# A change to a kernel

A Trainium2 kernel in raw Bass. Each change is traced through the code before it is run; then its result is given, and at the end why.

## The inputs

From the reference program:

~~~python
D_MODEL = 1024
BATCH = 1
SEQ = 256
DEPTH = 1
HEAD_DIM = 64
N_HEADS_TOTAL = D_MODEL // HEAD_DIM
N_HEADS_MOBA = N_HEADS_TOTAL // 2
N_HEADS_SWA = N_HEADS_TOTAL - N_HEADS_MOBA
N_KV_SWA = 2
GQA_GROUP = N_HEADS_SWA // N_KV_SWA
MIX_WIDTH = N_HEADS_TOTAL * HEAD_DIM
MOBA_BLOCK = 256
MOBA_TOPK = 3
MOBA_QCHUNK = 16
SWA_WINDOW = 128
N_BUCKETS = 32
MAX_DISTANCE = 128
D_FF = 4 * D_MODEL
EPS = 1e-6
W_A = N_HEADS_MOBA * HEAD_DIM
W_QB = N_HEADS_SWA * HEAD_DIM
W_KVB = N_KV_SWA * HEAD_DIM
D_IN = 3 * W_A + W_QB + 2 * W_KVB
MIX_WIDTH_2 = 256
CONV_K = 3
GMLP_GROUPS = 4
GMLP_CHUNK = 128
SB_HEADS = MIX_WIDTH_2 // HEAD_DIM
FOX_HEADS = MIX_WIDTH_2 // HEAD_DIM
Q_BLOCK = 128
N_BRANCH = 4
FFN_HIDDEN = -(-8 * D_MODEL // (3 * 256)) * 256
IN_SPLIT_SIZES = (MIX_WIDTH_2, MIX_WIDTH_2, MIX_WIDTH_2, 2 * MIX_WIDTH_2, MIX_WIDTH_2, MIX_WIDTH_2, MIX_WIDTH_2,
                  MIX_WIDTH_2, MIX_WIDTH_2, MIX_WIDTH_2, FOX_HEADS, N_BRANCH * D_MODEL)
def setup_inputs(seed=0):
    out = dict(first_inputs(seed))
    for name, value in second_inputs(seed + 1).items():
        if name != "x":
            out[name + "_2"] = value
    return out
def setup_inputs(seed=0):
    import zlib
    import numpy as np
    out = dict(_drawn_inputs(seed))
    spreads = {}
    factors = {'sinks': 6.327,
     'b1': 5.465,
     'b2': 8.0,
     'gmlp_ln_g_2': 6.344,
     'gmlp_ln_b_2': 26.21,
     'fox_q_norm_g_2': 8.0,
     'fox_k_norm_g_2': 8.0,
     'b_spatial_2': 3.483,
     'norm_ffn_g_2': 3.115}
    for name, (base, spread) in spreads.items():
        noise = np.random.default_rng([zlib.crc32(name.encode()), seed]).standard_normal(out[name].shape)
        drawn = base * np.exp(spread * noise) if base else spread * noise
        out[name] = __import__('jax').numpy.asarray(drawn.astype(out[name].dtype))
    for name, factor in factors.items():
        out[name] = (out[name] * factor).astype(out[name].dtype)
    return out
~~~

## The kernel

This version passes the check below. Parts that the changes do not touch are left out, as marked.

~~~python
import numpy as np
import concourse.bass as bass
from concourse import mybir
from contextlib import ExitStack
P = 128
ROWS = 256
RT = ROWS // P
D = 1024
KT = D // P
HD = 64
SCALE = HD ** -0.5
EPS = 1e-6
NEG = -1e30
BIG = 3e38
N_HEADS = 16
N_MOBA = 8
N_KV = 2
WINDOW = 128
N_BUCKETS = 32
MAX_DISTANCE = 128
W_A = N_MOBA * HD
W_KV = N_KV * HD
D_IN = 3 * W_A + (N_HEADS - N_MOBA) * HD + 2 * W_KV
D_FF = 4 * D
MIX = 256
FF2 = 2816
N_BRANCH = 4
UNIT = 1024
RING = 4
FIRST_RING = 6
AHEAD = 3
DIST = 384
WMASK_ROW = 64
COPIES = 16
AUG = 36
C_CB, C_CC, C_CX, C_UV = 0, MIX, 2 * MIX, 3 * MIX
C_SBQ, C_SBK, C_SBV = 5 * MIX, 6 * MIX, 7 * MIX
C_FXQ, C_FXK, C_FXV, C_F = 8 * MIX, 9 * MIX, 10 * MIX, 11 * MIX
C_GATE = C_F + 4
V_N0, V_N2, V_C, V_EARLY = 0, 8, 16, 24
V_B1, V_NMIX, V_NFFN, V_CONV, V_GQ, V_GK, V_BSP, V_ROWS = 24, 56, 64, 72, 78, 79, 80, 84
C_SH1, C_SC1, C_G1, C_SH2, C_SC2, C_G2 = range(6)
M_SH1, M_SC1, M_SH2, M_SC2 = 0, 8, 16, 24
U_PROJ1 = 0
U_OUT1 = U_PROJ1 + D_IN // P
U_UP1 = U_OUT1 + KT
U_DOWN1 = U_UP1 + D_FF // P
U_PROJ2 = U_DOWN1 + D_FF // P
U_GB = U_PROJ2 + 22
U_OUT2 = U_GB + N_BRANCH * (KT + 2)
U_UP2 = U_OUT2 + KT
U_DOWN2 = U_UP2 + 2 * FF2 // P
U_END = U_DOWN2 + FF2 // P
ADA_FIRST = 2 * KT
ADA_UNITS = 5 * KT
def ada_after(u):
    return {5: 1, 6: 1, 7: 1, 8: 1, 9: 1, 10: 1, 11: 1, 12: 1, 13: 1, 14: 1, 15: 1, 16: 1, 17: 2, 18: 2, 19: 2, 20: 3, 21: 3}.get(u, 0)
def ada_units_after(u):
    first = ADA_FIRST + sum(ada_after(v) for v in range(u))
    return list(range(first, first + ada_after(u)))
def first_stream():
    order = [("ada", i) for i in range(ADA_FIRST)]
    i = ADA_FIRST
    for u in range(U_UP1):
        order.append(("w", u))
        order += [("ada", i + j) for j in range(ada_after(u))]
        i += ada_after(u)
    assert i == ADA_UNITS
    return order
BIAS_AFTER = [5, 17]
STREAM = first_stream()
PLACE = {item: place for place, item in enumerate(STREAM)}
def raw_place(u):
    if u < U_UP1:
        place = PLACE[("w", u)]
        return place % FIRST_RING, place // FIRST_RING + 1
    return u % RING, (u - U_UP1) // RING + 1
PROJ_SLOTS = {0: [12, 13], 1: [14], 2: [15, 16], 3: [17]}
OUT_SLOT = 5
SPLIT_SLOTS = {0: [15, 16], 1: [17], 2: [18], 4: [19], 6: [20], 8: [21], 10: [22], 12: [23], 14: [24], 16: [25], 17: [26]}
# ... lines 81 to 84 left out
N_IN1, N_Y1, N_FF1, N_Y2, N_MIX, N_FF2 = range(6)
RSTD_ORDER = [(N_IN1, 0), (N_IN1, 1), (N_Y1, 0), (N_FF1, 0), (N_Y1, 1), (N_FF1, 1),
              (N_Y2, 0), (N_MIX, 0), (N_Y2, 1), (N_MIX, 1), (N_FF2, 0), (N_FF2, 1)]
SQUARE_ORDER = [(n, r) for n in (N_IN1, N_FF1, N_MIX, N_FF2) for r in range(RT)]
X_PROJ1, X_UP1, X_PROJ2, X_OUT2, X_UP2 = range(5)
X_COUNT = RT * KT
PE_STEPS = {
# ... lines 92 to 97 left out
ACT_STEPS = {
# ... lines 99 to 102 left out
DVE_STEPS = {
# ... lines 104 to 108 left out
def steps_at(table, i):
    return [item for item, unit in table.items() if unit == i]
def build_program(nc, a):
    f32, f32r = mybir.dt.float32, mybir.dt.float32r
    ACT = mybir.ActivationFunctionType
    ALU = mybir.AluOpType
    AX = mybir.AxisListType
# ... lines 116 to 130 left out
    bias_dram = nc.dram_tensor("bias_by_distance", [N_HEADS, COPIES, DIST], f32, kind="Internal").ap()
    ctx = ExitStack()
    with ctx:
        def sb(name, shape, dt=f32, scope=ctx):
            return scope.enter_context(nc.sbuf_tensor(name, shape, dt))
        def sem(name):
            return ctx.enter_context(nc.semaphore(name))
# ... lines 138 to 141 left out
        xT = sb("xT", [P, KT, 2 * ROWS], f32r)
        x_eps = sb("x_rows", [P, RT, D + 16])[:, :, 0:D + 1]
        x = x_eps[:, :, 0:D]
        xr = sb("rows_tmp", [P, RT, D])
# ... lines 146 to 151 left out
        vT = sb("vT", [P, V_ROWS])
# ... lines 153 to 156 left out
        G1 = sb("G1", [P, D])
# ... lines 158 to 182 left out
        rstd = sb("rstd", [P, 6, RT])
# ... lines 184 to 228 left out
        acc = [ctx.enter_context(nc.psum_tensor(f"acc{i}", [P, 512], f32)) for i in range(4)]
        aux = [ctx.enter_context(nc.psum_tensor(f"aux{i}", [P, 512], f32)) for i in range(4)]
        first_full = [sem(f"first_full{i}") for i in range(FIRST_RING)]
        raw_full = [sem(f"raw_full{i}") for i in range(RING)]
        rounded, split_ready, unit_done, rows_ready = sem("rounded"), sem("split_ready"), sem("unit_done"), sem("rows_ready")
# ... lines 234 to 238 left out
        vec2_loaded, gain_loaded = sem("vec2_loaded"), sem("gain_loaded")
# ... lines 240 to 246 left out
        ss_ready, rstd_ready, normed, resid = sem("ss_ready"), sem("rstd_ready"), sem("normed"), sem("resid")
        nt_ready, tmpT_done, xT_ready = sem("nt_ready"), sem("tmpT_done"), sem("xT_ready")
# ... lines 249 to 269 left out
        dve_step, pool_step = sem("dve_step"), sem("pool_step")
        out_ready, out_done = sem("out_ready"), sem("out_done")
        block = ctx.enter_context(nc.Block())
        def slot_of(u):
            return u % RING
        def raw_slot(r):
            return raw[:, r, :] if r < RING else raw_more[:, r - RING, :]
        def col_src(w, col):
            return w[:, :, col:col + P]
        def proj1_col(k):
            if k < 8:
                return k * P
            if 12 <= k < 16:
                return 3 * W_A + (k - 12) * P
            return 3 * W_A + 512 + (k - 16) * P
# ... lines 285 to 290 left out
        def _(sp):
            def full(k):
                return raw_full[k % RING]
            def slot8(k):
                return raw[:, k % RING, :].rearrange("p (t n) -> p t n", t=KT)
            def slot2(k):
                return raw[:, k % RING, :].rearrange("p (t n) -> p t n", t=2)
            def slot_free(place):
                if place >= FIRST_RING:
                    kind, i = STREAM[place - FIRST_RING]
                    sp.wait_ge(ada_used if kind == "ada" else split_ready, i + 1)
            def free(u):
                sp.wait_ge(split_ready, u - RING + 1)
            for place, (kind, k) in enumerate(STREAM):
# ... lines 305 to 330 left out
                if (kind, k) == ("w", U_OUT1):
                    sp.dma_start(G1[:, :], norm_gains[1].partition_broadcast(P)).then_inc(gain_loaded, 16)
                if (kind, k) == ("w", U_UP1 - 1):
                    for dst, src in [
# ... lines 335 to 341 left out
                        sp.dma_start(dst, src).then_inc(late_loaded, 16)
                    sp.wait_ge(g2_used, 1)
                    sp.dma_start(G2[0:1, :], a["b_ada"][:, D * C_G2:]).then_inc(g2_full, 16)
            sp.wait_ge(ada_used, ADA_UNITS)
            with sp.Fori(0, D_FF // P // RING) as i:
                for k in range(RING):
                    free(U_UP1 + RING * i + k)
                    sp.dma_start(slot8(U_UP1 + k), w1[:, :, bass.ds(RING * P * i + P * k, P)]).then_inc(full(U_UP1 + k), 16)
            sp.dma_start(xr[:, 1, :], norm_gains[3].partition_broadcast(P)).then_inc(gain2_loaded, 16)
            with sp.Fori(0, D_FF // P // RING) as i:
                for k in range(RING):
                    free(U_DOWN1 + RING * i + k)
                    sp.dma_start(raw[:, slot_of(U_DOWN1 + k), :], w2[bass.ds(RING * P * i + P * k, P), :])\
                        .then_inc(full(U_DOWN1 + k), 16)
            for k, (form, col, g) in enumerate(PROJ2):
                free(U_PROJ2 + k)
                if form == "narrow":
                    sp.dma_start(slot2(U_PROJ2 + k), w_in2[:, 2 * g:2 * g + 2, col:col + 512]).then_inc(full(U_PROJ2 + k), 16)
                else:
                    sp.dma_start(slot8(U_PROJ2 + k), col_src(w_in2, col)).then_inc(full(U_PROJ2 + k), 16)
            for n in range(N_BRANCH):
                u0 = U_GB + n * (KT + 2)
                for k in range(KT + 2):
                    free(u0 + k)
                    if k < KT:
                        src = w_in2_rows[P * k:P * (k + 1), C_GATE + D * n:C_GATE + D * (n + 1)]
                    else:
                        src = w_branch[n, P * (k - KT):P * (k - KT + 1), :]
                    sp.dma_start(raw[:, slot_of(u0 + k), :], src).then_inc(full(u0 + k), 16)
            for k in range(KT):
                free(U_OUT2 + k)
                sp.dma_start(raw[:, slot_of(U_OUT2 + k), :], w_out2[P * k:P * (k + 1), :]).then_inc(full(U_OUT2 + k), 16)
            with sp.Fori(0, FF2 // P // 2) as i:
                for k in range(RING):
                    free(U_UP2 + RING * i + k)
                    sp.dma_start(slot8(U_UP2 + k), w_up2[:, :, bass.ds(2 * P * i + FF2 * (k % 2) + P * (k // 2), P)])\
                        .then_inc(full(U_UP2 + k), 16)
            for k in range(FF2 // P):
                free(U_DOWN2 + k)
# ... lines 381 to 387 left out
        def _(pool):
            steps = [0]
            def link(ins):
                steps[0] += 1
                ins.then_inc(pool_step, 1)
                pool.wait_ge(pool_step, steps[0])
            def rsqrt(out, tmp, in_, scale, n, done):
                link(nc.gpsimd.tensor_scalar(tmp, in_, scale, EPS, ALU.mult, ALU.add))
                nc.gpsimd.tensor_tensor(out, tmp, mhalf[:, 0:n], ALU.pow).then_inc(done, 1)
# ... lines 397 to 423 left out
            def norm_rstd(n, r):
                mean = ss[:, n, r, 0:1]
                if n in (N_Y1, N_Y2):
                    mean = ms[:, n, r:r + 1]
                    squared = 4 * (N_Y1, N_Y2).index(n) + 2 * r
                    pool.wait_ge(bank_squared, squared + 1)
                    link(nc.gpsimd.tensor_scalar(mean, ss[:, n, r, 0:1], 1.0, EPS, ALU.mult, ALU.add))
                    pool.wait_ge(bank_squared, squared + 2)
                    link(nc.gpsimd.tensor_tensor(mean, mean, ss[:, n, r, 1:2], ALU.add))
                else:
                    pool.wait_ge(ss_ready, SQUARE_ORDER.index((n, r)) + 1)
                nc.gpsimd.tensor_tensor(rstd[:, n, r:r + 1], mean, mhalf[:, 0:1], ALU.pow).then_inc(rstd_ready, 1)
# ... lines 436 to 477 left out
        def _(act):
            A = nc.scalar.activation
            def round_unit(full, raw_unit, wait_full, wait_free, s):
                act.wait_ge(full, wait_full)
                if wait_free is not None:
                    act.wait_ge(unit_done, wait_free)
                A(wh[:, s, :], raw_unit, ACT.Copy).then_inc(rounded, 1)
            def round_static(u):
                if u < U_END:
                    r, count = raw_place(u)
                    full = (first_full if u < U_UP1 else raw_full)[r]
                    round_unit(full, raw_slot(r), 16 * count, u - RING + 1 if u >= RING else None, slot_of(u))
            def round_looped(u0, i, k):
                s, count = raw_place(u0 + k)
                round_unit(raw_full[s], raw_slot(s), 16 * count + 16 * i, u0 + k - RING + 1 + RING * i, s)
            junk = [t[:, 0:D + 1] for t in (act_all, val_all)]
            def square_rows(n, r):
                A(junk[r if n == N_IN1 else 1], x_eps[:, r, :], ACT.Square, scale=D ** -0.5, accum_out=ss[:, n, r, 0:1]).then_inc(ss_ready, 1)
            def square_banks(n, r, rows, u_last):
                for c in range(2):
                    g = 2 * r + c
                    if g < 3:
                        act.wait_ge(rows_ready, 3 * rows + g + 1)
                    else:
                        act.wait_ge(unit_done, u_last + 1)
                    A(junk[0][:, 512 * c:512 * (c + 1)], acc[g][:, :], ACT.Square, scale=D ** -0.5, accum_out=ss[:, n, r, c:c + 1])\
                        .then_inc(bank_squared, 1)
            def from_transposed(t, r, kts, scale, bias=None):
                for kt in kts:
                    if kt % 4 == 0:
                        act.wait_ge(nt_ready, 4 * t + 2 * r + kt // 4 + 1)
                    if kt >= 4:
                        act.wait_ge(xT_ready, X_COUNT * t + (4 if r == 0 else KT + 2 * ((kt - 4) // 2 + 1)))
                    elif t > 0:
                        act.wait_ge(xT_ready, X_COUNT * t)
                    src = aux[2 * r + kt // 4][:, P * (kt % 4):P * (kt % 4 + 1)]
                    kw = {} if bias is None else {"bias": bias[:, kt:kt + 1]}
                    A(tmpT[:, kt % 4, P * r:P * (r + 1)], src, ACT.Identity, scale=scale[:, kt:kt + 1], **kw).then_inc(tmpT_done, 1)
            def from_transposed_plain(t, r):
                for half in range(2):
                    act.wait_ge(nt_ready, 4 * t + 2 * r + half + 1)
                    act.wait_ge(xT_ready, X_COUNT * t + (KT * r + 4 if half else 0))
                    A(tmpT[:, :, P * r:P * (r + 1)], aux[2 * r + half][:, :].rearrange("p (t n) -> p t n", t=4), ACT.Copy)\
                        .then_inc(tmpT_done, 4)
            def from_transposed_both(t, scale, bias, units):
                for kt in range(KT):
                    if kt % 2 == 0:
                        act.wait_ge(nt_ready, 4 * t + kt // 2 + 1)
                    if kt >= 4:
                        act.wait_ge(xT_ready, X_COUNT * t + 4 * ((kt - 4) // 2 + 1))
                    A(tmpT[:, kt % 4, :], aux[kt // 2][:, ROWS * (kt % 2):ROWS * (kt % 2) + ROWS], ACT.Identity,
                      scale=scale[:, kt:kt + 1], bias=bias[:, kt:kt + 1]).then_inc(tmpT_done, 2)
                    if kt in units:
                        round_static(units[kt])
# ... lines 532 to 535 left out
            act.wait_ge(vec_ready, 1)
            A(cT[:, :], vT[:, V_C:V_C + KT], ACT.Silu).then_inc(c_ready, 1)
            act.wait_ge(ada_zeroed2, 3)
            act.dma_start(ada_sum[0:1, 2 * D:], a["b_ada"][:, 2 * D:5 * D]).then_inc(ada_bias2, 16)
            act.wait_ge(relw_made, 2)
            for dst, src in [
                (relw[0:N_BUCKETS, :], a["rel_bias"]),
                (onehot[:, :], a["bucket_onehot"]),
                (sinks[:, :], a["sinks"][0].partition_broadcast(P)),
            ]:
                act.dma_start(dst, src).then_inc(misc_loaded, 16)
            late = [(V_B1, 32, a["b1"][0].rearrange("(t p) -> t p", p=P)),
                    (V_NMIX, KT, a["norm_mix_g_2"][0].rearrange("(t p) -> t p", p=P)),
                    (V_NFFN, KT, a["norm_ffn_g_2"][0].rearrange("(t p) -> t p", p=P)),
                    (V_CONV, 6, a["w_conv_2"][0].rearrange("j (t p) -> (j t) p", p=P)),
                    (V_BSP, 4, a["b_spatial_2"][0])]
            for row, n, src in late:
                act.dma_start(vrows2[row - V_EARLY:row - V_EARLY + n, :], src).then_inc(vec2_loaded, 16)
            for row, src in ((V_GQ, a["fox_q_norm_g_2"]), (V_GK, a["fox_k_norm_g_2"])):
                for half in range(2):
                    act.dma_start(vrows2[row - V_EARLY:row - V_EARLY + 1, HD * half:HD * (half + 1)], src).then_inc(vec2_loaded, 16)
            for r in range(RT):
                act.wait_ge(x_loaded, 16 * RT)
                square_rows(N_IN1, r)
            act.wait_ge(dist_done, 1)
            A(dist_rows[:, :], aux[1][0:N_HEADS, 0:DIST], ACT.Copy).then_inc(dist_copied, 1)
            act.wait_ge(dist_copied, 1)
            act.dma_start(bias_dram, dist_rows[:, :].unsqueeze(1).to_broadcast([N_HEADS, COPIES, DIST])).then_inc(dist_stored, 16)
            for r in range(RT):
                act.wait_ge(rstd_ready, r + 1)
                A(xr[:, r, :], x[:, r, :], ACT.Copy, scale=rstd[:, N_IN1, r:r + 1]).then_inc(normed, 1)
            act.wait_ge(vec_cols, 2)
            A(vT[:, V_EARLY:], aux[2][:, 0:V_ROWS - V_EARLY], ACT.Copy).then_inc(vec_ready, 1)
            for kt in range(KT):
                act.wait_ge(mod_psum, kt // 4 + 1)
# ... lines 571 to 595 left out
            def exp_head(h):
                for r in range(RT):
                    act.wait_ge(scored, 2 * h + r + 1)
                    lo, n = (0, 128) if r == 0 else (129, 256)
                    if N_MOBA <= h < N_HEADS:
                        n += 1
                    if r == 0 and h >= 2:
                        act.wait_ge(pt_psum, h - 1 if h < N_HEADS else h)
                    b = h % 2 if h < N_HEADS else 1
                    A(probs[:, b, lo:lo + n], logits[:, b, lo:lo + n], ACT.Exp, bias=nmax[:, h, r:r + 1], scale=-1.0,
                      accum_out=lsum[:, h, r:r + 1]).then_inc(exped, 1)
            def scale_head(h):
                b = h % 2
                act.wait_ge(sums_inverted, h + 1)
                A(probs[:, b, 0:128], probs[:, b, 0:128], ACT.Copy, scale=rsum[:, h, 0:1])
                A(probs[:, b, 129:385], probs[:, b, 129:385], ACT.Copy, scale=rsum[:, h, 1:2]).then_inc(p_scaled, 1)
            def copy_probsT(h):
                b = h % 2 if h < N_HEADS else 1
                act.wait_ge(pt_psum, h + 1)
                if h >= 2:
                    act.wait_ge(pv_done, h - 1 if h < N_HEADS else h)
                src = aux[2] if h < N_HEADS else aux[1]
                A(probsT[:, b, :], src[:, 0:384], ACT.Copy).then_inc(pt_copied, 1)
# ... lines 619 to 634 left out
            def gain_rows(g):
                for half in range(2):
                    act.wait_ge(g_psum, 2 * g + half + 1)
                    A((G1, G2)[g][:, 512 * half:512 * (half + 1)], aux[half][:, :], ACT.Copy).then_inc(g_ready, 1)
# ... lines 639 to 651 left out
            with act.Fori(0, D_FF // P // RING) as i:
                for k in range(RING):
# ... lines 654 to 659 left out
                    if k == 1:
                        act.wait_ge(g2_used, i + 1)
                        act.dma_start(xr[:, 0, :], w_ada_rows[bass.ds(P * i, P), D * C_G2:]).then_inc(g2_full, 16)
            with act.Fori(0, D_FF // P // RING - 1) as i:
                for k in range(RING):
# ... lines 665 to 667 left out
            act.wait_ge(ws_psum, 1)
            A(wspT[:, :, :], aux[2][:, :].rearrange("p (g t) -> p g t", g=4), ACT.Copy).then_inc(ws_copied, 1)
            act.wait_ge(late_loaded, 16 * 6)
            A(wfh[:, :, :], wf[:, :, :], ACT.Copy).then_inc(wf_split, 1)
            square_banks(N_Y2, 0, ROWS_DOWN1, U_PROJ2 - 1)
            round_static(U_PROJ2)
            act.wait_ge(resid, 3)
            square_rows(N_MIX, 0)
            round_static(U_PROJ2 + 1)
            square_banks(N_Y2, 1, ROWS_DOWN1, U_PROJ2 - 1)
            round_static(U_PROJ2 + 2)
            nmix = vT[:, V_NMIX:V_NMIX + KT]
            from_transposed(X_PROJ2, 0, range(KT), nmix)
            act.wait_ge(resid, 4)
            square_rows(N_MIX, 1)
            round_static(U_PROJ2 + 3)
            from_transposed(X_PROJ2, 1, range(KT), nmix)
            for k in range(22):
                if k >= 1:
                    round_static(U_PROJ2 + k + AHEAD)
                act.wait_ge(unit_done, U_PROJ2 + k + 1)
                if k == 3:
                    for r in range(RT):
                        A(gu[:, r, :], acc[r][:, :], ACT.Gelu_apprx_tanh).then_inc(acc_free, 1)
                elif 4 <= k < 6:
                    A(sbT[:, k - 4, :], acc[k - 2][:, 0:ROWS], ACT.Copy, scale=SCALE).then_inc(acc_free, 1)
                elif 6 <= k < 8:
                    A(sbT[:, k - 4, :], acc[k - 6][:, 0:ROWS], ACT.Copy).then_inc(acc_free, 1)
                elif k == 11:
                    for r in range(RT):
                        A(svq[:, r, :], acc[2 + r][:, :], ACT.Copy).then_inc(acc_free, 1)
                elif k == 15:
                    for r in range(RT):
                        A(fkv[:, r, :], acc[r][:, :], ACT.Copy).then_inc(acc_free, 1)
                elif 16 <= k < 20:
                    A(cbc[:, k - 16, :], acc[(2, 3, 0, 1)[k - 16]][:, 0:ROWS], ACT.Copy).then_inc(acc_free, 1)
            def softplus_parts(h):
                act.wait_ge(z_psum, h + 1)
                buf = logits[:, 0, 0:384]
                if h >= 1:
                    act.wait_ge(w_exped, h)
                A(buf, aux[0][:, 0:384], ACT.Abs).then_inc(z_abs, 1)
                act.wait_ge(z_abs, h + 1)
                A(buf, buf, ACT.Exp, scale=-1.0).then_inc(z_exp, 1)
                act.wait_ge(z_exp, h + 1)
                A(buf, buf, ACT.Ln, bias=1.0).then_inc(z_ln, 1)
# ... lines 714 to 769 left out
            from_transposed_plain(X_OUT2, 0)
            round_static(U_OUT2 + AHEAD)
            from_transposed_plain(X_OUT2, 1)
            for k in range(RING, KT):
                round_static(U_OUT2 + k)
            act.wait_ge(resid, 5)
            square_rows(N_FF2, 0)
            for k in range(AHEAD):
                round_static(U_UP2 + k)
            nffn = vT[:, V_NFFN:V_NFFN + KT]
            from_transposed(X_UP2, 0, range(4), nffn)
            act.wait_ge(resid, 6)
            square_rows(N_FF2, 1)
            from_transposed(X_UP2, 0, range(4, KT), nffn)
            from_transposed(X_UP2, 1, range(KT), nffn)
            with act.Fori(0, FF2 // P // 2) as i:
                for k in range(RING):
                    round_looped(U_UP2 + AHEAD, i, k)
                    act.wait_ge(unit_done, U_UP2 + k + 1 + RING * i)
                    act.wait_ge(hid_ready, RING + D_FF // P + 2 * i + k // 2 - 1)
                    A(act_t[:, k, :], acc[k][:, ROWS:], ACT.Copy).then_inc(part_copied, 1)
                    if k % 2 == 1:
                        act.wait_ge(acc_free, F_PROJ2 + RING * i + k)
                        A(act_t[:, k - 1, :], val_t[:, k - 1, :], ACT.Silu).then_inc(silu_done, 1)
# ... lines 794 to 796 left out
        def _(dve):
            V = nc.vector
            steps = [0]
            def link(ins):
                steps[0] += 1
                ins.then_inc(dve_step, 1)
                dve.wait_ge(dve_step, steps[0])
            def low_unit(wait, r, s):
                dve.wait_ge(rounded, wait)
                V.tensor_tensor(wl[:, s, :], raw_slot(r), wh[:, s, :].bitcast(f32), ALU.subtract).then_inc(split_ready, 1)
            def low_static(u):
                if u < U_END:
                    low_unit(u + 1, raw_place(u)[0], slot_of(u))
            def split(dst, src, done):
                link(V.tensor_copy(dst[:, 0:ROWS], src))
                V.tensor_tensor(dst[:, ROWS:], src, dst[:, 0:ROWS].bitcast(f32), ALU.subtract).then_inc(done, 1)
            def normalise(n, r):
                dve.wait_ge(rstd_ready, RSTD_ORDER.index((n, r)) + 1)
                V.tensor_scalar(xr[:, r, :], x[:, r, :], rstd[:, n, r:r + 1], None, ALU.mult).then_inc(normed, 1)
            def split_columns(t, r, kts, n):
                for kt in kts[::n]:
                    dve.wait_ge(tmpT_done, X_COUNT * t + KT * r + kt + n)
                    src = tmpT[:, kt % 4:kt % 4 + n, P * r:P * (r + 1)]
                    hi, lo = (xT[:, kt:kt + n, o + P * r:o + P * (r + 1)] for o in (0, ROWS))
                    link(V.tensor_copy(hi, src))
                    V.tensor_tensor(lo, src, hi.bitcast(f32), ALU.subtract).then_inc(xT_ready, n)
            def split_both(t, units):
                for kt in range(0, KT, 2):
                    dve.wait_ge(tmpT_done, X_COUNT * t + 2 * kt + 4)
                    src, dst = tmpT[:, kt % 4:kt % 4 + 2, :], xT[:, kt:kt + 2, :]
                    link(V.tensor_copy(dst[:, :, 0:ROWS], src))
                    V.tensor_tensor(dst[:, :, ROWS:], src, dst[:, :, 0:ROWS].bitcast(f32), ALU.subtract).then_inc(xT_ready, 4)
                    if kt + 1 in units:
                        low_static(units[kt + 1])
            def gated(n, r, c, gain):
                dve.wait_ge(bank_squared, 4 * (N_Y1, N_Y2).index(n) + 2 * r + c + 1)
                cols = slice(512 * c, 512 * (c + 1))
                ins = V.tensor_tensor(xr[:, r, cols], acc[2 * r + c][:, :], gain[:, cols], ALU.mult)
                if c == 1:
                    link(ins)
            def gated_residual(n, r):
                dve.wait_ge(rstd_ready, RSTD_ORDER.index((n, r)) + 1)
                V.scalar_tensor_tensor(out=x[:, r, :], in0=xr[:, r, :], scalar=rstd[:, n, r:r + 1], in1=x[:, r, :],
                                       op0=ALU.mult, op1=ALU.add).then_inc(resid, 1)
            def plain_residual(r, rows, u_last, half_done=None):
                for c in range(2):
                    g = 2 * r + c
                    if g < 3:
                        dve.wait_ge(rows_ready, 3 * rows + g + 1)
                    else:
                        dve.wait_ge(unit_done, u_last + 1)
                    xs = x[:, r, 512 * c:512 * (c + 1)]
                    ins = V.tensor_tensor(xs, acc[g][:, :], xs, ALU.add)
                    if half_done is not None:
                        ins.then_inc(half_done, 1)
                    elif c == 1:
                        ins.then_inc(resid, 1)
            V.memset(ada_sum[:, D * C_SH1:D * (C_SH1 + 1)], 0.0).then_inc(ada_zeroed, 1)
            V.memset(val_t[:, :, :], 0.0).then_inc(hid_ready, RING)
            dve.wait_ge(vec_cols, 1)
            V.tensor_copy(vT[:, 0:V_EARLY], aux[0][:, 0:V_EARLY]).then_inc(vec_ready, 1)
            dve.wait_ge(c_ready, 1)
            dve.wait_ge(ada_bias, 16)
            def ada(i):
                chunk, kt = divmod(i, KT)
                place = PLACE[("ada", i)]
                dve.wait_ge(first_full[place % FIRST_RING], 16 * (place // FIRST_RING + 1))
                if i >= 1:
                    dve.wait_ge(ada_used, i)
                sums = ada_sum[:, D * chunk:D * (chunk + 1)]
                V.scalar_tensor_tensor(out=sums, in0=raw_slot(place % FIRST_RING), scalar=cT[:, kt:kt + 1], in1=sums,
                                       op0=ALU.mult, op1=ALU.add).then_inc(ada_used, 1)
            for i in range(ADA_FIRST):
                ada(i)
            def sum_columns(dst, banks, count, halves=(0, 1)):
                for half in halves:
                    dve.wait_ge(mod_psum, count + half + 1)
                    V.reduce_sum(dst[:, 4 * half:4 * half + 4], banks[half][:, :].rearrange("p (t n) -> p t n", t=4),
                                 axis=AX.X).then_inc(mod_summed, 1)
# ... lines 876 to 901 left out
            def scale_head(h):
                dve.wait_ge(exped, 2 * h + 2)
                link(V.reciprocal(rsum[:, h, :], lsum[:, h, :]))
                V.tensor_scalar(probs[:, 1, 0:128], probs[:, 1, 0:128], rsum[:, h, 0:1], None, ALU.mult)
                V.tensor_scalar(probs[:, 1, 129:385], probs[:, 1, 129:385], rsum[:, h, 1:2], None, ALU.mult).then_inc(p_scaled, 1)
# ... lines 907 to 951 left out
            with dve.Fori(0, D_FF // P // RING) as i:
                for k in range(RING):
# ... lines 954 to 958 left out
                    V.tensor_tensor(hid[:, RING * i + k, ROWS:], val_t[:, k, :], hid[:, RING * i + k, 0:ROWS].bitcast(f32),
                                    ALU.subtract).then_inc(hid_ready, 1)
                dve.wait_ge(g2_full, 16 * i + 32)
                dve.wait_ge(g2_used, i + 1)
                V.scalar_tensor_tensor(out=G2[:, :], in0=xr[:, 0, :], scalar=cT[:, bass.ds(i, 1)], in1=G2[:, :],
                                       op0=ALU.mult, op1=ALU.add).then_inc(g2_used, 1)
            with dve.Fori(0, D_FF // P // RING - 1) as i:
                for k in range(RING):
                    low_unit(U_DOWN1 + AHEAD + k + 1 + RING * i, slot_of(U_DOWN1 + AHEAD + k), slot_of(U_DOWN1 + AHEAD + k))
            dve.wait_ge(wf_split, 1)
            V.tensor_tensor(wfl[:, :, :], wf[:, :, :], wfh[:, :, :].bitcast(f32), ALU.subtract).then_inc(wf_split, 1)
            V.tensor_scalar(gqs[:, :], vT[:, V_GQ:V_GQ + 1], SCALE, None, ALU.mult)
            dve.wait_ge(g_ready, 4)
            low_static(U_PROJ2 - 1)
            gated(N_Y2, 0, 0, G2)
            gated(N_Y2, 0, 1, G2)
            gated_residual(N_Y2, 0)
            low_static(U_PROJ2)
            normalise(N_MIX, 0)
            low_static(U_PROJ2 + 1)
            gated(N_Y2, 1, 0, G2)
            gated(N_Y2, 1, 1, G2)
            split_columns(X_PROJ2, 0, range(4), 2)
            gated_residual(N_Y2, 1)
            split_columns(X_PROJ2, 0, range(4, KT), 2)
            low_static(U_PROJ2 + 2)
            low_static(U_PROJ2 + 3)
            normalise(N_MIX, 1)
            split_columns(X_PROJ2, 1, range(KT), 2)
            V.memset(xcp[:, :, 0:2], 0.0)
            for k in range(22):
                if k >= 1:
                    low_static(U_PROJ2 + k + AHEAD)
                if k == 5:
                    for r in range(RT):
                        dve.wait_ge(acc_free, F_UP1 + r + 1)
                        link(V.bn_stats(bnst[:, r, :], gu[:, r, MIX:]))
                        V.bn_aggr(bnag[:, r, :], bnst[:, r, :]).then_inc(ln_stat, 1)
# ... lines 997 to 1031 left out
            def merge(n, r):
                dve.wait_ge(gated_out, 4 * n + 2 * r + 2)
                V.tensor_tensor(merged[:, r, :], merged[:, r, :], sig[:, r, :], ALU.add).then_inc(merged_ready, 2)
# ... lines 1035 to 1095 left out
            split_columns(X_OUT2, 0, range(4), 4)
            low_static(U_OUT2 + AHEAD - 1)
            merge(N_BRANCH - 1, 1)
            low_static(U_OUT2 + AHEAD)
            split_columns(X_OUT2, 0, range(4, KT), 4)
            split_columns(X_OUT2, 1, range(KT), 4)
            for k in range(RING, KT):
                low_static(U_OUT2 + k)
            plain_residual(0, ROWS_OUT2, U_UP2 - 1)
            normalise(N_FF2, 0)
            low_static(U_UP2)
            plain_residual(1, ROWS_OUT2, U_UP2 - 1)
            split_columns(X_UP2, 0, range(4), 4)
            normalise(N_FF2, 1)
            split_columns(X_UP2, 0, range(4, KT), 4)
            split_columns(X_UP2, 1, range(4), 2)
            low_static(U_UP2 + 1)
            split_columns(X_UP2, 1, range(4, KT), 2)
            low_static(U_UP2 + 2)
            with dve.Fori(0, FF2 // P // 2) as i:
                for k in range(RING):
                    low_unit(U_UP2 + AHEAD + k + 1 + RING * i, slot_of(U_UP2 + AHEAD + k), slot_of(U_UP2 + AHEAD + k))
                    dve.wait_ge(part_copied, RING * i + k + 1)
                    V.tensor_tensor(val_t[:, k, :], acc[k][:, 0:ROWS], act_t[:, k, :], ALU.add).then_inc(acc_free, 1)
                    if k % 2 == 1:
                        t = 2 * i + k // 2
                        dve.wait_ge(acc_free, F_PROJ2 + RING * i + k + 1)
                        dve.wait_ge(silu_done, t + 1)
                        V.tensor_tensor(val_t[:, k, :], val_t[:, k, :], act_t[:, k - 1, :], ALU.mult).then_inc(gate_up_done, 1)
                        dve.wait_ge(gate_up_done, t + 1)
                        V.tensor_copy(hid[:, t, 0:ROWS], val_t[:, k, :]).then_inc(hid_sq, 1)
                        dve.wait_ge(hid_sq, D_FF // P + t + 1)
                        V.tensor_tensor(hid[:, t, ROWS:], val_t[:, k, :], hid[:, t, 0:ROWS].bitcast(f32),
                                        ALU.subtract).then_inc(hid_ready, 1)
            for k in range(FF2 // P):
                low_static(U_DOWN2 + k + AHEAD)
# ... lines 1132 to 1134 left out
        def _(pe):
            mm = nc.tensor.matmul
            def transpose(out, in_, n=P):
                return mm(out, in_, ident[0:n, 0:n], start=True, stop=True, is_transpose=True)
            def col_unit(u, wait, bank, moving, waits=None):
                s = slot_of(u)
                pe.wait_ge(split_ready, wait)
                for kt in range(KT):
                    if waits is not None:
                        pe.wait_ge(xT_ready, waits(kt))
                    w = slice(P * kt, P * (kt + 1))
                    hi, lo = moving[:, kt, 0:ROWS], moving[:, kt, ROWS:]
                    mm(bank[:, 0:ROWS], wh[:, s, w], hi, start=(kt == 0), stop=False)
                    mm(bank[:, 0:ROWS], wh[:, s, w], lo, start=False, stop=False)
                    ins = mm(bank[:, 0:ROWS], wl[:, s, w], hi, start=False, stop=(kt == KT - 1))
                ins.then_inc(unit_done, 1)
            def both_unit(u, wait, bank, moving, waits=None):
                s = slot_of(u)
                pe.wait_ge(split_ready, wait)
                for kt in range(KT):
                    if waits is not None:
                        pe.wait_ge(xT_ready, waits(kt))
                    w = slice(P * kt, P * (kt + 1))
                    mm(bank[:, :], wh[:, s, w], moving[:, kt, :], start=(kt == 0), stop=False, skip_group_check=True)
                    ins = mm(bank[:, 0:ROWS], wl[:, s, w], moving[:, kt, 0:ROWS], start=False, stop=(kt == KT - 1),
                             skip_group_check=True)
                ins.then_inc(unit_done, 1)
            def three(bank, still, r, s, cols, first, last):
                hi, lo = still[:, P * r:P * (r + 1)], still[:, ROWS + P * r:ROWS + P * (r + 1)]
                mm(bank, hi, wh[:, s, cols], start=first, stop=False)
                mm(bank, hi, wl[:, s, cols], start=False, stop=False)
                return mm(bank, lo, wh[:, s, cols], start=False, stop=last)
            def narrow_half(u, g, bank, still, r):
                s = slot_of(u)
                pe.wait_ge(split_ready, u + 1)
                for j in range(2):
                    ins = three(bank[:, :], still[:, 2 * g + j, :], r, s, slice(512 * j, 512 * (j + 1)),
                                g == 0 and j == 0, g == 3 and j == 1)
                return ins
            def narrow_unit(u, g, banks, still):
                narrow_half(u, g, banks[0], still, 0)
                narrow_half(u, g, banks[1], still, 1).then_inc(unit_done, 1)
            def wide_half(u, still, r, first, last, bank_wait=None):
                s = slot_of(u)
                pe.wait_ge(split_ready, u + 1)
                for g in (2 * r, 2 * r + 1):
                    if bank_wait is not None:
                        pe.wait_ge(bank_wait[0], bank_wait[1] + g + 1)
                    ins = three(acc[g][:, :], still, r, s, slice(512 * (g % 2), 512 * (g % 2) + 512), first, last)
                    if last and g < 3:
                        ins.then_inc(rows_ready, 1)
                return ins
            def wide_unit(u, still, first, last, bank_wait=None):
                wide_half(u, still, 0, first, last, bank_wait)
                wide_half(u, still, 1, first, last, bank_wait).then_inc(unit_done, 1)
            def wide_rows(u0, still, ks, r, first, last):
                for k in ks:
                    ins = wide_half(u0 + k, still(k), r, k == first, k == last)
                    if r == RT - 1:
                        ins.then_inc(unit_done, 1)
            def to_columns(src, r, t, wait, count):
                pe.wait_ge(wait, count)
                for kt in range(KT):
                    ins = transpose(aux[2 * r + kt // 4][:, P * (kt % 4):P * (kt % 4 + 1)], src[:, r, P * kt:P * (kt + 1)])
                    if kt % 4 == 3:
                        ins.then_inc(nt_ready, 1)
            def to_columns_both(src, t, wait):
                for r in range(RT):
                    pe.wait_ge(wait, r + 1)
                    for kt in range(KT):
                        ins = transpose(aux[kt // 2][:, ROWS * (kt % 2) + P * r:ROWS * (kt % 2) + P * (r + 1)],
                                        src[:, r, P * kt:P * (kt + 1)])
                        if r == RT - 1 and kt % 2 == 1:
                            ins.then_inc(nt_ready, 1)
            def columns_ready(t):
                return lambda kt: X_COUNT * t + KT + 2 * (kt // 2) + 2
            def transpose_sums(chunk, banks):
                for t in range(KT):
                    lo = D * chunk + P * t
                    ins = transpose(banks[t // 4][:, P * (t % 4):P * (t % 4 + 1)], ada_sum[:, lo:lo + P])
                    if t % 4 == 3:
                        ins.then_inc(mod_psum, 1)
            def sums_to_rows(sums):
                for half in range(2):
                    mm(aux[half][:, :], ones[:, :], sums[:, 512 * half:512 * (half + 1)], start=True, stop=True).then_inc(g_psum, 1)
            def spin(bank, n):
                for _ in range(n):
                    mm(bank[:, 0:ROWS], ident[:, :], upper[:, 0:ROWS], start=True, stop=True)
            pe.wait_ge(consts_made, 1)
            pe.wait_ge(vec_loaded, 16 * 3)
            transpose(aux[0][:, 0:V_EARLY], vrows[:, :], V_EARLY).then_inc(vec_cols, 1)
            pe.wait_ge(misc_loaded, 16 * 3)
            mm(aux[1][0:N_HEADS, 0:DIST], relw[:, :], onehot[:, :], start=True, stop=True).then_inc(dist_done, 1)
            pe.wait_ge(vec2_loaded, 16 * 9)
            transpose(aux[2][:, 0:V_ROWS - V_EARLY], vrows2[:, :], V_ROWS - V_EARLY).then_inc(vec_cols, 1)
            pe.wait_ge(vec_ready, 2)
            pe.wait_ge(dist_copied, 1)
            to_columns_both(xr, X_PROJ1, normed)
            pe.wait_ge(consts_made, 4)
            pe.wait_ge(ada_used, KT)
            transpose_sums(C_SH1, acc[0:2])
            pe.wait_ge(ada_used, 2 * KT)
            transpose_sums(C_SC1, acc[2:4])
# ... lines 1238 to 1259 left out
            def head_operands(h):
                o = HD * (h % 2)
                if h < N_HEADS:
                    k = kT[o:o + HD, h // 2, :] if h < N_MOBA else kT[o:o + HD, 4 + (h - N_MOBA) // 4, :]
                    vc = HD * h if h < N_MOBA else W_A + HD * ((h - N_MOBA) // 4)
                    return qT[o:o + HD, h // 2, :], k, vall[:, :, vc:vc + HD], aux[h % 2], aux[2], aux[3]
                f = h - N_HEADS
                return (fT[o:o + HD, f // 2, :], fT[o:o + HD, 2 + f // 2, :], fkv[:, :, 256 + HD * f:256 + HD * (f + 1)],
                        aux[0], aux[1], aux[2])
# ... lines 1269 to 1282 left out
            def transpose_probs(h):
                b = h % 2 if h < N_HEADS else 1
                bank = head_operands(h)[4]
                pe.wait_ge(p_scaled, h + 1)
                if h >= 1:
                    pe.wait_ge(pt_copied, h)
                transpose(bank[:, 0:128], probs[:, b, 0:128])
                transpose(bank[:, 128:256], probs[:, b, 129:257])
                transpose(bank[:, 256:384], probs[:, b, 257:385]).then_inc(pt_psum, 1)
# ... lines 1292 to 1304 left out
            def weigh_pair(h):
                pe.wait_ge(pt_copied, h + 2)
                if h >= 2:
                    pe.wait_ge(mix_ready, h // 2)
                heads = [(HD * b, head_operands(h + b)[2], probsT[:, b, :]) for b in range(2)]
                for o, v, pT in heads:
                    mm(aux[3][o:o + HD, 0:ROWS], v[:, 0, :], pT[:, 0:ROWS], start=True, stop=False)
                for o, v, pT in heads:
                    mm(aux[3][o:o + HD, P:ROWS], v[:, 1, :], pT[:, ROWS:384], start=False, stop=True).then_inc(pv_done, 1)
            def out1_half(t, r):
                if t == 0 and r == 0:
                    pe.wait_ge(acc_free, F_PROJ1)
                pe.wait_ge(mix_ready, t + 1)
                ins = wide_half(U_OUT1 + t, xT[:, t, :], r, t == 0, t == KT - 1)
                if r == 1:
                    ins.then_inc(unit_done, 1)
# ... lines 1321 to 1537 left out
def bucket_table():
    dist = 255 - np.arange(DIST)
    n = np.maximum(dist, 0)
    exact = N_BUCKETS // 2
    large = exact + (np.log(np.maximum(n, 1).astype(np.float32) / exact) / np.float32(np.log(MAX_DISTANCE / exact))
                     * (N_BUCKETS - exact)).astype(np.int32)
    bucket = np.where(n < exact, n, np.minimum(large, N_BUCKETS - 1))
    t = np.zeros((WMASK_ROW + 1, DIST), np.float32)
    t[bucket, np.arange(DIST)] = 1.0
    t[N_BUCKETS, dist < 0] = NEG
    t[WMASK_ROW, dist >= WINDOW] = NEG
    return t
_INS = ["x", "c", "w_in", "w_out", "sinks", "rel_bias", "w_ada", "b_ada", "norm_gains", "w1", "b1", "w2", "b2",
# ... lines 1551 to 1553 left out
def kernel(**inputs):
# ... lines 1555 to 1558 left out
    for name in _INS:
        arr = np.ascontiguousarray(inputs[name])
        arrays["in_" + name] = arr
        aps[name] = nc.dram_tensor("in_" + name, arr.shape, mybir.dt.from_np(arr.dtype), kind="ExternalInput").ap()
    table = bucket_table()
    arrays["bucket_onehot"] = table
    aps["bucket_onehot"] = nc.dram_tensor("bucket_onehot", table.shape, mybir.dt.float32, kind="ExternalInput").ap()
    aps["out"] = nc.dram_tensor("out_rows", (1, ROWS, D), mybir.dt.float32, kind="ExternalOutput").ap()
# ... lines 1567 to 1570 left out
~~~

## The check

Each version is built for the chip and then run in the instruction-level simulator with its race detector on. The run must end, and the outputs must be finite and agree with the reference within bounds. A version can fail by a data race, a semaphore race, a deadlock, NaN or inf, wrong values, a read of memory that it has not written, or a refusal by the build. The simulator fills memory that was never written with NaN and refuses most reads of bytes that still belong to an earlier tile. The race detector takes semaphore waits and drains, with what follows from them, as order. Queue order serves between TensorE's matmuls and transposes, except in the row-tile case below; on another engine it does not order a compute instruction's write after an earlier compute instruction's read, whatever the distance. It also counts as data races, when nothing orders them, two engines on one PSUM bank and 32-partition quadrant, reads included; two matmuls from different row tiles of one tiling mode into one bank and quadrant; and two Pool instructions in which different Q7 cores both read or both write the same 16 partitions, the cores being counted from each operand's start partition. A wait on an engine's compute instruction covers its earlier compute instructions. Most reads of SBUF or PSUM bytes last written under another tensor's name are refused, padding included.

## Change 1, to the kernel above

~~~diff
--- before.py
+++ after.py
@@ -38,7 +38,7 @@
 C_FXQ, C_FXK, C_FXV, C_F = 8 * MIX, 9 * MIX, 10 * MIX, 11 * MIX
 C_GATE = C_F + 4
 V_N0, V_N2, V_C, V_EARLY = 0, 8, 16, 24
-V_B1, V_NMIX, V_NFFN, V_CONV, V_GQ, V_GK, V_BSP, V_ROWS = 24, 56, 64, 72, 78, 79, 80, 84
+V_B1, V_CONV, V_GQ, V_GK, V_BSP, V_ROWS = 24, 56, 62, 63, 64, 68
 C_SH1, C_SC1, C_G1, C_SH2, C_SC2, C_G2 = range(6)
 M_SH1, M_SC1, M_SH2, M_SC2 = 0, 8, 16, 24
 U_PROJ1 = 0
@@ -348,6 +348,8 @@
                     free(U_UP1 + RING * i + k)
                     sp.dma_start(slot8(U_UP1 + k), w1[:, :, bass.ds(RING * P * i + P * k, P)]).then_inc(full(U_UP1 + k), 16)
             sp.dma_start(xr[:, 1, :], norm_gains[3].partition_broadcast(P)).then_inc(gain2_loaded, 16)
+            sp.wait_ge(resid, RT)
+            sp.dma_start(G1[:, :], a["norm_mix_g_2"][0].partition_broadcast(P)).then_inc(gain_loaded, 16)
             with sp.Fori(0, D_FF // P // RING) as i:
                 for k in range(RING):
                     free(U_DOWN1 + RING * i + k)
@@ -368,6 +370,9 @@
                     else:
                         src = w_branch[n, P * (k - KT):P * (k - KT + 1), :]
                     sp.dma_start(raw[:, slot_of(u0 + k), :], src).then_inc(full(u0 + k), 16)
+                if n == 0:
+                    sp.wait_ge(normed, 3 * RT)
+                    sp.dma_start(G1[:, :], a["norm_ffn_g_2"][0].partition_broadcast(P)).then_inc(gain_loaded, 16)
             for k in range(KT):
                 free(U_OUT2 + k)
                 sp.dma_start(raw[:, slot_of(U_OUT2 + k), :], w_out2[P * k:P * (k + 1), :]).then_inc(full(U_OUT2 + k), 16)
@@ -513,6 +518,11 @@
                     src = aux[2 * r + kt // 4][:, P * (kt % 4):P * (kt % 4 + 1)]
                     kw = {} if bias is None else {"bias": bias[:, kt:kt + 1]}
                     A(tmpT[:, kt % 4, P * r:P * (r + 1)], src, ACT.Identity, scale=scale[:, kt:kt + 1], **kw).then_inc(tmpT_done, 1)
+            def high_columns(t, r):
+                for half in range(2):
+                    act.wait_ge(nt_ready, 4 * t + 2 * r + half + 1)
+                    A(xT[:, 4 * half:4 * half + 4, P * r:P * (r + 1)], aux[2 * r + half][:, :].rearrange("p (t n) -> p t n", t=4),
+                      ACT.Copy).then_inc(tmpT_done, 4)
             def from_transposed_plain(t, r):
                 for half in range(2):
                     act.wait_ge(nt_ready, 4 * t + 2 * r + half + 1)
@@ -545,8 +555,6 @@
             ]:
                 act.dma_start(dst, src).then_inc(misc_loaded, 16)
             late = [(V_B1, 32, a["b1"][0].rearrange("(t p) -> t p", p=P)),
-                    (V_NMIX, KT, a["norm_mix_g_2"][0].rearrange("(t p) -> t p", p=P)),
-                    (V_NFFN, KT, a["norm_ffn_g_2"][0].rearrange("(t p) -> t p", p=P)),
                     (V_CONV, 6, a["w_conv_2"][0].rearrange("j (t p) -> (j t) p", p=P)),
                     (V_BSP, 4, a["b_spatial_2"][0])]
             for row, n, src in late:
@@ -676,12 +684,11 @@
             round_static(U_PROJ2 + 1)
             square_banks(N_Y2, 1, ROWS_DOWN1, U_PROJ2 - 1)
             round_static(U_PROJ2 + 2)
-            nmix = vT[:, V_NMIX:V_NMIX + KT]
-            from_transposed(X_PROJ2, 0, range(KT), nmix)
+            high_columns(X_PROJ2, 0)
             act.wait_ge(resid, 4)
             square_rows(N_MIX, 1)
             round_static(U_PROJ2 + 3)
-            from_transposed(X_PROJ2, 1, range(KT), nmix)
+            high_columns(X_PROJ2, 1)
             for k in range(22):
                 if k >= 1:
                     round_static(U_PROJ2 + k + AHEAD)
@@ -776,12 +783,10 @@
             square_rows(N_FF2, 0)
             for k in range(AHEAD):
                 round_static(U_UP2 + k)
-            nffn = vT[:, V_NFFN:V_NFFN + KT]
-            from_transposed(X_UP2, 0, range(4), nffn)
+            high_columns(X_UP2, 0)
             act.wait_ge(resid, 6)
             square_rows(N_FF2, 1)
-            from_transposed(X_UP2, 0, range(4, KT), nffn)
-            from_transposed(X_UP2, 1, range(KT), nffn)
+            high_columns(X_UP2, 1)
             with act.Fori(0, FF2 // P // 2) as i:
                 for k in range(RING):
                     round_looped(U_UP2 + AHEAD, i, k)
@@ -813,6 +818,24 @@
             def normalise(n, r):
                 dve.wait_ge(rstd_ready, RSTD_ORDER.index((n, r)) + 1)
                 V.tensor_scalar(xr[:, r, :], x[:, r, :], rstd[:, n, r:r + 1], None, ALU.mult).then_inc(normed, 1)
+            def scaled_rows(r, count):
+                dve.wait_ge(gain_loaded, 16 * count)
+                dve.wait_ge(dve_step, steps[0])
+                dve.wait_ge(resid, 2 * RT + r + 1)
+                link(V.tensor_tensor(xr[:, r, :], x[:, r, :], G1[:, :], ALU.mult))
+            def normalise_scaled(n, r):
+                dve.wait_ge(rstd_ready, RSTD_ORDER.index((n, r)) + 1)
+                V.tensor_scalar(xr[:, r, :], xr[:, r, :], rstd[:, n, r:r + 1], None, ALU.mult).then_inc(normed, 1)
+            def normalise_by_rows(n, r, count):
+                dve.wait_ge(gain_loaded, 16 * count)
+                dve.wait_ge(rstd_ready, RSTD_ORDER.index((n, r)) + 1)
+                V.scalar_tensor_tensor(out=xr[:, r, :], in0=x[:, r, :], scalar=rstd[:, n, r:r + 1], in1=G1[:, :],
+                                       op0=ALU.mult, op1=ALU.mult).then_inc(normed, 1)
+            def low_columns(t, r, half):
+                dve.wait_ge(tmpT_done, X_COUNT * t + KT * r + 4 * half + 4)
+                hi, lo = (xT[:, 4 * half:4 * half + 4, o + P * r:o + P * (r + 1)] for o in (0, ROWS))
+                V.tensor_tensor(lo, aux[2 * r + half][:, :].rearrange("p (t n) -> p t n", t=4), hi.bitcast(f32), ALU.subtract)\
+                    .then_inc(xT_ready, 4)
             def split_columns(t, r, kts, n):
                 for kt in kts[::n]:
                     dve.wait_ge(tmpT_done, X_COUNT * t + KT * r + kt + n)
@@ -851,6 +874,9 @@
                         ins.then_inc(half_done, 1)
                     elif c == 1:
                         ins.then_inc(resid, 1)
+                    else:
+                        steps[0] += 1
+                        ins.then_inc(dve_step, 1)
             V.memset(ada_sum[:, D * C_SH1:D * (C_SH1 + 1)], 0.0).then_inc(ada_zeroed, 1)
             V.memset(val_t[:, :, :], 0.0).then_inc(hid_ready, RING)
             dve.wait_ge(vec_cols, 1)
@@ -974,17 +1000,18 @@
             gated(N_Y2, 0, 1, G2)
             gated_residual(N_Y2, 0)
             low_static(U_PROJ2)
-            normalise(N_MIX, 0)
+            normalise_by_rows(N_MIX, 0, 2)
             low_static(U_PROJ2 + 1)
             gated(N_Y2, 1, 0, G2)
             gated(N_Y2, 1, 1, G2)
-            split_columns(X_PROJ2, 0, range(4), 2)
+            low_columns(X_PROJ2, 0, 0)
             gated_residual(N_Y2, 1)
-            split_columns(X_PROJ2, 0, range(4, KT), 2)
+            low_columns(X_PROJ2, 0, 1)
             low_static(U_PROJ2 + 2)
             low_static(U_PROJ2 + 3)
-            normalise(N_MIX, 1)
-            split_columns(X_PROJ2, 1, range(KT), 2)
+            normalise_by_rows(N_MIX, 1, 2)
+            low_columns(X_PROJ2, 1, 0)
+            low_columns(X_PROJ2, 1, 1)
             V.memset(xcp[:, :, 0:2], 0.0)
             for k in range(22):
                 if k >= 1:
@@ -1102,15 +1129,17 @@
             for k in range(RING, KT):
                 low_static(U_OUT2 + k)
             plain_residual(0, ROWS_OUT2, U_UP2 - 1)
-            normalise(N_FF2, 0)
+            scaled_rows(0, 3)
+            normalise_scaled(N_FF2, 0)
             low_static(U_UP2)
             plain_residual(1, ROWS_OUT2, U_UP2 - 1)
-            split_columns(X_UP2, 0, range(4), 4)
-            normalise(N_FF2, 1)
-            split_columns(X_UP2, 0, range(4, KT), 4)
-            split_columns(X_UP2, 1, range(4), 2)
+            scaled_rows(1, 3)
+            low_columns(X_UP2, 0, 0)
+            normalise_scaled(N_FF2, 1)
+            low_columns(X_UP2, 0, 1)
+            low_columns(X_UP2, 1, 0)
+            low_columns(X_UP2, 1, 1)
             low_static(U_UP2 + 1)
-            split_columns(X_UP2, 1, range(4, KT), 2)
             low_static(U_UP2 + 2)
             with dve.Fori(0, FF2 // P // 2) as i:
                 for k in range(RING):
@@ -1225,7 +1254,7 @@
             transpose(aux[0][:, 0:V_EARLY], vrows[:, :], V_EARLY).then_inc(vec_cols, 1)
             pe.wait_ge(misc_loaded, 16 * 3)
             mm(aux[1][0:N_HEADS, 0:DIST], relw[:, :], onehot[:, :], start=True, stop=True).then_inc(dist_done, 1)
-            pe.wait_ge(vec2_loaded, 16 * 9)
+            pe.wait_ge(vec2_loaded, 16 * 7)
             transpose(aux[2][:, 0:V_ROWS - V_EARLY], vrows2[:, :], V_ROWS - V_EARLY).then_inc(vec_cols, 1)
             pe.wait_ge(vec_ready, 2)
             pe.wait_ge(dist_copied, 1)
~~~

### Trace

1. Diff in order.
- The vT column constants drop V_NMIX and V_NFFN, and V_ROWS goes from 84 to 68.
- SP gains two DMAs into G1. One follows `resid` >= 2 and the other `normed` >= 6, and each adds 16 to `gain_loaded`.
- ACT gains `high_columns`, which goes from aux to the high part of xT and increments `tmpT_done`.
- Two entries leave `late`.
- ACT's X_PROJ2 and X_UP2 evacuations change to `high_columns`.
- DVE gains `scaled_rows`, `normalise_scaled`, `normalise_by_rows` and `low_columns`. `plain_residual` now increments `dve_step` at c == 0.
- DVE's call sites change.
- The PE wait on `vec2_loaded` goes from 16*9 to 16*7.

2. Do the vector rows still line up? Relative to V_EARLY = 24, B1 takes rows 0..31, CONV 32..37, GQ 38, GK 39 and BSP 40..43. That is 44 = 68 - 24 rows with no gap. The DMAs are 3 in `late` plus 4 for the two gains, so 7*16 = 112, which is the new wait. The transpose takes 44 partitions, writes aux[2][:, 0:44], and ACT copies 44 columns into `vT[:, V_EARLY:]`. Every row is written before it is read. The allocation line of vrows2 and any other use of the dropped names are left out.

3. Second G1 DMA: can it overwrite a G1 still being read? The printed Y2 calls use G2. The Y1 calls are left out, but `gated` reads the gain on DVE and `gated_residual` follows with `resid`. At `resid` = 2 both Y1 rows are finished, and a wait on an engine's compute instruction covers its earlier compute instructions. The first load's completion also belongs to that chain, because G1 had to be loaded to be used. The producer of `resid` = 2 precedes X_UP1, while SP stands after freeing UP1 units, so this wait closes no cycle.

4. Third G1 DMA: `normed` reaches 2 from N_IN1 (ACT), 4 after N_FF1 and 6 after N_MIX rows 0 and 1. Each `normalise_by_rows` waits `gain_loaded` >= 32 and increments `normed` on the very instruction that reads G1. Thus at 6 both reads are complete and the second DMA has landed. Could 32 be met by increments of the third DMA? That DMA is issued only after both waiters at 32 have passed. 48 is then unambiguous. SP reaches this wait after ten branch units, whose `free` calls already need proj2 progress, so no deadlock arises.

5. `normalise_by_rows(N_MIX, r, 2)`: x row r was written by `gated_residual`. The `rstd_ready` wait (8 for row 0, 10 for row 1) goes through ACT's `square_rows`, which waited `resid` 3 or 4. This orders the x write and the read of xr[:, r]. The output is x * rstd * gain, and the gain varies along D in the row layout, which equals the former per-column scale after transposing. All operands are SBUF fp32.

6. `high_columns(X_PROJ2, 0)`: ACT overwrites xT[:, 0:4, 0:128], then xT[:, 4:8, 0:128]. Who may still read them? PE's matmuls of UP1 read xT and come earlier in PE's queue than the transposes that raise `nt_ready`. The Trainium skill's PSUM page says matmuls start and complete in program order. DVE's older reads of the high part precede `xT_ready`, which PE awaited. The ACT write into f32r is the same kind of rounding that makes `wh`.

7. `low_columns`: for t = 2, r = 0, half = 0 it waits `tmpT_done` >= 32 + 0 + 4 = 36, half 1 waits 40, and row 1 waits 44 and 48. ACT adds 4 per half, reaching 36, 40, 44 and 48. The subtract reads one PSUM operand, aux[2r+half], and one SBUF operand, so the skill's limit of one PSUM tensor input on VectorE is kept. It reads the bank after ACT's read of that bank has finished. ACT meanwhile may read the next bank, which is a different one.

8. Aux is now read by DVE after `tmpT_done`. Can PE rewrite a bank under it? Row 1's transposes use aux[2] and aux[3] while row 0 uses aux[0] and aux[1]. A later aux writer would follow proj2 units that wait on xT; `xT_ready` is raised by the DVE instruction that reads aux. Calls of `spin` and the first proj2 waits are left out, so nothing is guessed there. The count per t remains 16, so `columns_ready(t)` gives 16t + 10 for kt = 0, 1 and 16t + 16 for kt = 6, 7. All are reachable with steps of 4, and a jump only passes later.

9. The removed ACT waits on `xT_ready` guarded tmpT. The next tmpT writer is `from_transposed_plain(X_OUT2, ...)`, which waits `xT_ready` >= 48, after the last DVE split from tmpT. ACT's writes in the k loop follow `unit_done`, which follows DVE's xT work through PE.

10. Do removed DVE `link` calls expose anything? `gqs` is written before `gated`, whose c == 1 link covers it. The xcp memset lies after the altered calls. `low_columns` has no dependence on a preceding DVE write to high xT, since ACT wrote it.

11. `scaled_rows(0, 3)`: x[:, 0, 0:512] comes from c == 0, which now raises `dve_step` and steps[0] by one. x[:, 0, 512:1024] comes from c == 1, raising `resid` to 5 after Y1's 2 and Y2's 2. Both are waited on (`dve_step` at steps[0], `resid` at 2*2+0+1 = 5). Row 1 waits `resid` 6. The final residual passes `half_done` by its signature's design, and then steps[0] is untouched; its call is left out.

12. `scaled_rows` writes xr before any new rstd wait. Are PE transposes of xr for N_MIX finished? DVE waited `tmpT_done` up to 48, which ACT raised after `nt_ready`, so they are. The write ends with `link`, and `normalise_scaled` then multiplies in place, element for element. PE sees row 0 only after `normed`.

13. X_UP2: `high_columns(X_UP2, 0)` writes columns 0..127 of xT while out2 may still have row 1 matmuls. Those read columns 128..255 and 384..511. Row 0's matmuls preceded `resid` 5, hence `normed` and the transposes. `low_columns` writes 256..383, also row 0 only. For row 1, `resid` 6 needed `unit_done` of U_UP2 - 1, so every out2 matmul is over.

14. Cycle check around X_UP2. DVE: residual 0, scale 0, normalise 0 (Pool, from ACT's square at `resid` 5), low unit, residual 1, scale 1, then low columns of row 0 (ACT, after PE transposes). ACT does row 0's high columns, then waits `resid` 6, already raised before DVE blocks. Square 1, rstd, normalise 1 and row 1 follow. `low_static(U_UP2 + 1)` is later but nothing before it needs that unit; ACT rounded units U_UP2..+2 earlier. In proj2, DVE blocks in `low_columns(X_PROJ2, 0, 0)` before `gated_residual(N_Y2, 1)`; ACT's `high_columns` needs only transposes of row 0, whose `normed` is already raised.

15. Weighing: no printed fault was found. The riskiest new access is DVE's read of aux after `tmpT_done`, closed by `.then_inc(xT_ready, 4)` on that instruction and PE's xT waits. Next is the reuse of G1, closed by `sp.wait_ge(normed, 3 * RT)`. The remainder lies in left-out lines. The forecast is that the version passes.

Verdict before the run: it passes the check (chance of passing: 84 in 100).

### Result

The version passed the check.

## Why change 1 passed

A near version failed with a data race:

~~~text
RaceCondition: Single-core race (core 0)
READ(x_rows) without proper synchronization with prior op WRITE(x_rows) which is DVE instruction #555, but this READ is only synchronized with DVE instructions through #554.
Prior Instruction I-2749 : DVE TensorTensor wait:S[rows_ready]>=31 out=[dt.float32@x_rows_set:[[2080, 128], [1, 512]]] in=[dt.float32@acc0_set:[[512, 128], [1, 512]], dt.float32@x_rows_set:[[2080, 128], [1, 512]]] op=AluOpType.add 
[cut]
~~~

From that version to this one:

~~~diff
--- before.py
+++ after.py
@@ -821,4 +821,6 @@
             def scaled_rows(r, count):
                 dve.wait_ge(gain_loaded, 16 * count)
+                dve.wait_ge(dve_step, steps[0])
+                dve.wait_ge(resid, 2 * RT + r + 1)
                 link(V.tensor_tensor(xr[:, r, :], x[:, r, :], G1[:, :], ALU.mult))
             def normalise_scaled(n, r):
@@ -873,4 +875,7 @@
                     elif c == 1:
                         ins.then_inc(resid, 1)
+                    else:
+                        steps[0] += 1
+                        ins.then_inc(dve_step, 1)
             V.memset(ada_sum[:, D * C_SH1:D * (C_SH1 + 1)], 0.0).then_inc(ada_zeroed, 1)
             V.memset(val_t[:, :, :], 0.0).then_inc(hid_ready, RING)
~~~

The easiest place to break is `scaled_rows`. It reads `x[:, r, :]` on VectorE right after `plain_residual` wrote both halves there. The old `normalise` waited for `rstd_ready`, which Pool raises only after ACT's `square_rows`, itself behind `resid`; that chain ordered the writes. `scaled_rows` runs ahead of that wait and has to order itself. It does so with `dve.wait_ge(dve_step, steps[0])` for the c == 0 half, counted by `ins.then_inc(dve_step, 1)`, and `dve.wait_ge(resid, 2 * RT + r + 1)`, 5 and 6, for the c == 1 half.

The near version lacked both waits and the increment. Its message names the write as the VectorE add into 512 columns of x_rows, #555, with the read synchronised only through #554. `rows_ready` >= 31 fits only g = 0 in `3 * rows + g + 1`, since 30 is a multiple of 3, so it is a row 0, c == 0 half. The reader is cut off; it is likely `scaled_rows(0, 3)`.

The deciding rule is that VectorE queue order does not make a same-engine read-after-write safe. The message applies it, and the Trainium skill's VectorE page states it, with stale tails measured between consecutive instructions.

On a chip. No chip run of this version is shown, and a pass in the simulator leaves that open.

The trace in hindsight. The forecast was right. Step 11 decided it: it pairs the c == 0 half with `dve_step` and the c == 1 half with `resid` 5 and 6, and the near version failed without exactly those lines. Step 15 ranked the aux read and the reuse of G1 above this place, though the near run shows this one breaking. Steps 2, 3, 8 and 11 leaned partly on left-out lines: other uses of the dropped names, the Y1 calls, the first proj2 waits and the final residual call. The pass settles these for the checker.

To carry over. When a VectorE read is moved ahead of a wait that passed through other engines, check that a semaphore wait or an explicit drain still orders every earlier VectorE write of those bytes, each half of a split write included.
